# A change to a kernel

A Trainium2 kernel in Tile. Each change is traced through the code before it is run; then its result is given, and at the end why.

## The inputs

From the reference program:

~~~python
D_MODEL = 1024
BATCH = 1
SEQ = 512
DEPTH = 1
DEC_BATCH = 1
DEC_SEQ = 1024
PAST_LEN = 128
CONV_WIDTH = D_MODEL
CONV_KERNEL = 31
CONV_PAD = CONV_KERNEL // 2
SGU_WIDTH = D_MODEL
SGU_GROUPS = 8
SGU_GROUP_DIM = SGU_WIDTH // SGU_GROUPS
CHUNK = 128
RMS_EPS = 1e-6
LN_EPS = 1e-5
IN_COLS_LIST = [CONV_WIDTH, CONV_WIDTH, CONV_WIDTH, SGU_WIDTH, SGU_WIDTH, SGU_WIDTH, D_MODEL, D_MODEL]
IN_COLS = int(sum(IN_COLS_LIST))
IN_SPLITS = [int(v) for v in np.cumsum(IN_COLS_LIST)[:-1]]
kernel_name = "hybrid_conv_sgu_gated_encoder"
_first_inputs = setup_inputs
_narrow_inputs = setup_inputs
~~~

The reference program's inputs, by name, type and shape:

~~~text
x_prompt: float32 [1, 512, 1024]
x_sample: float32 [1, 1024, 1024]
c_prompt: float32 [1, 1024]
c_sample: float32 [1, 1024]
w_ada: float32 [1, 1024, 3072]
b_ada: float32 [1, 3072]
g_pre: float32 [1, 1024]
w_in: float32 [1, 1024, 8192]
conv_w: float32 [1, 31, 1024]
conv_b: float32 [1, 1024]
conv_ln_g: float32 [1, 1024]
conv_ln_b: float32 [1, 1024]
conv_proj: float32 [1, 1024, 1024]
sgu_ln_g: float32 [1, 1024]
sgu_ln_b: float32 [1, 1024]
sgu_ws: float32 [1, 8, 128, 128]
sgu_bs: float32 [1, 8, 128]
sgu_proj: float32 [1, 1024, 1024]
w_out: float32 [1, 1024, 1024]
g_post: float32 [1, 1024]
~~~

## The kernel

This version passes the check below. Parts that the changes do not touch are left out, as marked.

~~~python
from contextlib import ExitStack
import concourse.bass as bass
import concourse.tile as tile
from concourse import mybir
from concourse._compat import with_exitstack
F32 = mybir.dt.float32
F32R = mybir.dt.float32r
I32 = mybir.dt.int32
AF = mybir.ActivationFunctionType
ALU = mybir.AluOpType
P = 128
D = 1024
NK = 8
T = 512
KW = 31
PAD = 15
RMS_EPS = 1e-6
LN_EPS = 1e-5
WKW = T + 32
# ... lines 20 to 26 left out
LAG = 1.0
PLAIN = 5.25
PROD = PLAIN / 2
LEAD_LOAD = 4 * PLAIN
LEAD_SPLIT = 2.4 * PLAIN
class Step:
    def __init__(self, mm, a1=None, d1=None, a2=None, d2=None, pre=None, dur=PLAIN, need=None, act=0.6):
        self.mm, self.a1, self.d1, self.a2, self.d2, self.pre = mm, a1, d1, a2, d2, pre
# ... lines 35 to 42 stand in the diff
        self.j, self.i, self.k = j, i, 0
class Act:
    def __init__(self, a, b):
        self.t = [a, b]
    def hi(self, k):
        return self.t[k // 4][:, 0, k % 4, :]
    def lo(self, k):
        return self.t[k // 4][:, 1, k % 4, :]
@with_exitstack
def layer_kernel(ctx: ExitStack, tc, x_p, x_s, xt_p, xt_a, xt_b, par, w_blk, w_v, cproj, sproj, w_out, w_ada, w_gate, wsT, bs,
                 b_gate, g_post, y_p, y_s):
    nc = tc.nc
    cst = ctx.enter_context(tc.tile_pool(name="cst", bufs=1))
    s16 = ctx.enter_context(tc.tile_pool(name="s16", bufs=7))
    c8p = ctx.enter_context(tc.tile_pool(name="c8p", bufs=1))
    ring = ctx.enter_context(tc.tile_pool(name="ring", bufs=4))
    tp = ctx.enter_context(tc.tile_pool(name="tp", bufs=1))
# ... lines 60 to 70 stand in the diff
        return s16.tile([P, NK, T], F32, tag="s", name="S")
    def opnd():
        return s16.tile([P, 2, 4, T], F32R, tag="s", name="A")
    def c8():
        return c8p.tile([P, 4160], F32, tag="c8", name="c8")
    def new_act():
        return Act(opnd(), opnd())
# ... lines 78 to 83 left out
    clk = {"pe": 0.0, "dve": 0.0, "act": 0.0}
    def dv(cost, fn):
        fn()
        clk["dve"] += cost
    def dwait(t):
        clk["dve"] = max(clk["dve"], t)
    def ac(cost, fn):
        fn()
        clk["act"] = max(clk["act"], clk["dve"] + 0.1) + cost
        return clk["act"] + 0.15
    def until(t):
        while clk["dve"] < t:
            yield "wait"
    def load(dst, src):
        SP.dma_start(dst, src)
        return clk["dve"] + 5.0
# ... lines 100 to 133 left out
    GP.affine_select(out=ident, in_=ones, pattern=[[1, P]], compare_op=ALU.is_equal, fill=0.0,
                     base=0, channel_multiplier=-1)
# ... lines 136 to 141 left out
    steps = []
    starts = []
    ev = {}
    def at(t, kind, fn):
        ev.setdefault((t, kind), []).append(fn)
    def raw_tile():
        return ring.tile([P, D], F32, tag="raw", name="raw")
    def part_tile(n):
        return ring.tile([P, D], F32R, tag=n, name=n)
    live = {"raw": 0}
# ... lines 152 to 158 left out
    def unit_load(u):
        if u.raw is None:
            u.raw = raw_get(u.src)
    def load_some(s):
        while loadq and loadq[0][0] <= s and live["raw"] < 4:
            unit_load(loadq.pop(0)[1])
# ... lines 165 to 172 stand in the diff
            u.hi = part_tile("hi")
# ... lines 174 to 189 stand in the diff
    pe_items = []
    def poll(now):
        for it in list(pe_items):
# ... lines 193 to 196 left out
    def fill(t_end, n=1000):
        while clk["dve"] < t_end and n > 0 and bg:
            i = 0
            while i < len(bg):
# ... lines 201 to 203 left out
                elif r == "wait":
# ... lines 205 to 210 left out
    def force(gen, done):
        while not done():
            r = next(gen, None)
            if r is None:
                if gen in bg:
                    bg.remove(gen)
                assert done(), "the job ended early"
                return
            if r == "wait":
                clk["dve"] += 0.3
                poll(clk["dve"])
    class Tile:
        pass
    def pe_later(lag, cost, fn):
        box = {}
        def go(now):
            box["b"] = fn()
            box["t"] = now
        pe_items.append((clk["dve"] + lag, cost, go))
        return box
    def ready(box):
        while "b" not in box or clk["dve"] < box["t"] + 0.3:
            yield "wait"
    def parts(src):
        hi, lo = wk(dt=F32R), wk(dt=F32R)
        yield from until(ac(0.53, lambda: S.copy(hi, src)))
        dv(0.62, lambda: V.tensor_sub(lo, src, hi.bitcast(F32)))
        yield "op"
        return hi, lo
# ... lines 240 to 246 stand in the diff
        box = pe_later(LAG, 0.43, go)
        yield from ready(box)
        return box["b"]
    def sum_squares(get):
        q, sq, done = [], {}, {}
        def add(j):
            dwait(done[j])
            dv(0.62, lambda: V.tensor_add(q[j % 2], q[j % 2], sq.pop(j)))
# ... lines 255 to 269 left out
    def rstd_bcast(q, eps):
        b = yield from bcast_mean(q)
        v, y, tt, uu = wk(), wk(), wk(), wk()
        dv(0.62, lambda: V.tensor_scalar(v, b, eps, None, op0=ALU.add))
        yield "op"
        for c, f in rsqrt_ops(y, v, tt, uu, 0.73, 0.47):
            dv(c, f)
            yield "op"
        return y
# ... lines 279 to 285 stand in the diff
            while free and nxt < NK and nxt in t.hglu:
# ... lines 287 to 295 stand in the diff
                continue
            ch = active[0]
            if len(active) > 1 and ch is last:
                ch = active[1]
            win = hgs[ch.i][:, ch.k:ch.k + w]
            wt = prm[:, PC["conv_w"] + ch.j * KW + ch.k:PC["conv_w"] + ch.j * KW + ch.k + 1]
            acc = ch.acc
            if ch.k == 0:
                b = pc("conv_b", ch.j)
                dv(0.1 + 0.5 * w / 1000, lambda: V.tensor_scalar(acc, win, wt, b, op0=ALU.mult, op1=ALU.add))
            else:
                dv(0.13 + w / 960 + (0 if ch is not last else 0.12),
                   lambda: V.scalar_tensor_tensor(acc, in0=win, scalar=wt, in1=acc, op0=ALU.mult, op1=ALU.add))
            last = ch
            ch.k += 1
            if ch.k == KW:
                active.remove(ch)
                free.append(ch.i)
                out(ch.j, acc)
            yield "op"
    def ln_gen(t, acc):
# ... lines 317 to 328 left out
        s_ = yield from tree(lambda j: acc[j])
# ... lines 330 to 357 left out
    def mm_rows(banks, u, act, kc, rows=range(4)):
# ... lines 359 to 371 left out
    def mm_prod(dst, wh, wl, a, first, last):
        wh3 = wh.rearrange("p (k c) -> p k c", k=4)
        wl3 = wl.rearrange("p (k c) -> p k c", k=4)
        for k in range(4):
            hi, lo = a[:, 0, k, :], a[:, 1, k, :]
            st, sp = first and k == 0, last and k == 3
            PE.matmul(dst, lhsT=wh3[:, k, :], rhs=hi, start=st, stop=False, skip_group_check=True)
            PE.matmul(dst, lhsT=wh3[:, k, :], rhs=lo, start=False, stop=False, skip_group_check=True)
            PE.matmul(dst, lhsT=wl3[:, k, :], rhs=hi, start=False, stop=sp, skip_group_check=True)
    def add_step(st, *units):
# ... lines 382 to 389 stand in the diff
            box[0] = b
        st = add_step(Step(mm, a1, d1, a2, d2, pre, need=need), u)
        def quarter(b, wh, wl, q):
            box[0] = b
            mm_quarter(b, wh, wl, act(), q)
        st.quarter = quarter
        return st
    def split_act(act, k, src):
        hi, lo = act.hi(k), act.lo(k)
        def a():
            S.copy(hi, src["f"])
# ... lines 401 to 403 left out
    def put(dst, src):
        SP.dma_start(dst, src)
    def steps_v(t, need=None):
        for h in range(2):
# ... lines 408 to 416 stand in the diff
                        t.v = t.v_home()
                        t.bn = smp.tile([P, 4, 12], F32, tag="bn", name="bn", bufs=1)
                    for i in range(4):
                        S.activation(t.v[:, i, h * T:(h + 1) * T], banks[i], AF.Gelu_apprx_tanh)
                def d1(h=h):
                    for i in range(4):
                        dv(0.65, lambda: V.bn_stats(out=t.bn[:, i, h * 6:h * 6 + 6], in_=t.v[:, i, h * T:(h + 1) * T]))
                def d2(h=h):
# ... lines 425 to 432 left out
                    for i in range(4):
                        dv(0.65, lambda: V.tensor_scalar(t.v[:, i, :], t.v[:, i, :], mv[:, i, 0:1], r[:, i:i + 1],
                                                         op0=ALU.subtract, op1=ALU.mult))
                    if t.after_v:
                        t.after_v()
                last = kc == 3
# ... lines 439 to 445 stand in the diff
        return m
    def mix_out(mx, m, g):
        V.scalar_tensor_tensor(
            mx.rearrange("p (i q) -> p i q", i=4), in0=m.rearrange("p (i q) -> p i q", i=4),
            scalar=pc("sln_g", g), in1=bias_t[:, g:g + 1, :].to_broadcast([P, 4, P]),
            op0=ALU.mult, op1=ALU.add)
    def mul_m(t, co, b, s_, mB, src):
        f = wk()
        dv(0.66, lambda: V.tensor_mul(f, b, s_))
        dv(0.7, lambda: V.tensor_add(f, f, mB))
        src["f"] = f
    def steps_o(t, final, on_end=None):
        for h in range(2):
            banks = []
            for kc in range(4):
# ... lines 461 to 467 stand in the diff
                            for i in range(4):
                                for c in (1, 2, 3):
                                    mm_rows(banks, t.wl[c - 1], t.m, c, (i,))
                        return
                    mm_rows(banks, u, t.m, kc)
                def a1(h=h, kc=kc, banks=banks):
                    if kc == 3:
# ... lines 475 to 478 left out
                        for i in range(4):
                            S.activation(junk, banks[i], AF.Square, scale=1.0 / 32, accum_out=t.q[:, h, i:i + 1])
                def d1(h=h, kc=kc, banks=banks):
                    if kc == 3:
                        if h == 1 and final:
                            out_last(t, banks)
                            return
                        c = slice(h * T, h * T + T)
                        for i in range(4):
# ... lines 488 to 494 stand in the diff
                        t.o_begun = True
                    st.extra = start
# ... lines 497 to 500 left out
    def out_rstd(t, i0, n):
# ... lines 502 to 527 left out
    def prompt_steps(t):
        for j in range(NK):
            bv, bg_, st = {}, {}, {}
            def a1(st=st, bg_=bg_):
                st["s"] = wk()
                S.activation(st["s"], bg_[0], AF.Sigmoid)
            def d1(j=j, st=st, bv=bv):
                h = st["s"]
                dv(0.62, lambda: V.tensor_mul(h, bv[0], h))
# ... lines 537 to 544 stand in the diff
            def a1(g=g, b=b):
                if g == 0:
                    t.u = slot()
                S.activation(t.u[:, g, :], b[0], AF.Gelu_apprx_tanh)
            col_step(t, w_blk[24 + g], lambda: t.h, a1=a1, box=b)
        for g in range(NK):
            b, st, src = {}, {}, {}
            def pre(g=g, st=st):
                st["m"] = mix_mm(t, g)
                return 1.1
            def a1(b=b, st=st):
                st["z"] = wk()
                S.activation(st["z"], b[0], AF.Silu)
            def d1(g=g, st=st, src=src):
                if g == 0:
                    t.hB = new_act()
                mx = wk()
# ... lines 562 to 566 left out
            def a2(g=g, src=src):
                split_act(t.hB, g, src)[0]()
            def d2(g=g, src=src):
# ... lines 570 to 572 left out
        def gB(co):
            b = {}
            def a1():
# ... lines 576 to 578 left out
        def pB(co):
            b = {}
            def d1():
                if co == 0:
                    t.mB = slot()
                s_ = sg.pop(co)
# ... lines 585 to 587 left out
        for co in range(1, NK):
# ... lines 589 to 591 left out
        def gA(co):
            b = {}
            def a1():
# ... lines 595 to 598 left out
        def Z(j):
            b, st, src = {}, {}, {}
            def a1():
# ... lines 602 to 608 left out
            def d1():
# ... lines 610 to 613 left out
            def a2():
                split_act(t.hA, j, src)[0]()
            def d2():
                split_act(t.hA, j, src)[1]()
            col_step(t, w_blk[16 + j], lambda: t.h, a1=a1, d1=d1, a2=a2, d2=d2, box=b)
        for co in range(NK):
# ... lines 620 to 623 left out
        for co in range(NK):
            b, src = {}, {}
            def d1(co=co, b=b, src=src):
# ... lines 627 to 629 left out
            def a2(co=co, src=src):
                split_act(t.m, co, src)[0]()
            def d2(co=co, src=src):
                split_act(t.m, co, src)[1]()
            col_step(t, cproj[co], lambda: t.hA, d1=d1, a2=a2, d2=d2, box=b)
        steps_o(t, False)
    def prompt_conv(t):
        c = c8()
        hgs = [c[:, i * WKW:i * WKW + T + 2 * PAD] for i in range(3)]
        for h in hgs:
            dv(0.08, lambda: V.memset(h[:, 0:PAD], 0.0))
# ... lines 641 to 648 stand in the diff
    halves = (sa, sb)
    A = {}
    ud = {}
    s4d = {}
    def norm_gen(t):
        tiles = {}
        def fetch(j):
            if j < NK:
                x = wk()
                tiles[j] = (x, load(x, t.xt[:, j, :]))
# ... lines 659 to 668 left out
    def plain_gen(t, c, keep, place=lambda: True):
        tiles, acts = {}, {}
        def fetch(k):
            if k < 4:
                x = wk()
                tiles[k] = (x, load(x, t.xt[:, 4 * c + k, :]))
        def lo(k):
            kg = 4 * c + k
            x, t1 = acts.pop(k)
            yield from until(t1)
            dv(0.68, lambda: V.scalar_tensor_tensor(
                o[:, 1, k, :], in0=x, scalar=s_t[:, 1, kg:kg + 1], in1=o[:, 0, k, :].bitcast(F32),
                op0=ALU.add, op1=ALU.subtract))
            yield "op"
        while not place():
            yield "wait"
# ... lines 685 to 703 left out
    done = set()
    def norms():
# ... lines 706 to 708 left out
    def prep1():
        while "norms" not in done:
            yield "wait"
# ... lines 712 to 714 left out
    def prep2():
        while (1, 1) not in done:
            yield "wait"
        yield from plain_gen(sb, 0, done)
        while not t0.out_done:
            yield "wait"
        o = {n: opnd() for n in ("S3", "S2", "S1")}
        A.update(o)
        tiles = {}
        def fetch(k):
            if k < 4:
                r = {}
                for h, c in ((0, 0), (1, 0), (1, 1), (0, 1)):
                    x = wk()
                    r[h, c] = (x, load(x, ud[h, 4 * c + k]))
                tiles[k] = r
        fetch(0)
        for k in range(4):
# ... lines 733 to 741 left out
            def lo_(n, src, bias, t1):
                hi, lo = o[n][:, 0, k, :], o[n][:, 1, k, :]
                yield from until(t1)
                if bias is None:
                    dv(0.65, lambda: V.tensor_sub(lo, src, hi.bitcast(F32)))
                else:
                    dv(0.68, lambda: V.scalar_tensor_tensor(lo, in0=src, scalar=bias, in1=hi.bitcast(F32),
                                                            op0=ALU.add, op1=ALU.subtract))
                yield "op"
# ... lines 751 to 763 left out
    def prep3():
        while "S" not in done:
            yield "wait"
# ... lines 767 to 772 left out
        t1 = {}
# ... lines 774 to 784 left out
    def mix_gen(t):
# ... lines 786 to 790 left out
        for g in range(NK):
            ask(g + 1)
            box = boxes.pop(g)
            yield from ready(box)
            mx = wk()
# ... lines 796 to 798 left out
        t.mixed = True
    pairs = []
    def pair(src1, src2, finish):
        u1, u2 = Unit(src1, len(steps)), Unit(src2, len(steps))
        w = {}
        st = {}
        i0 = len(steps)
        def half(tl, i):
            return tl[:, i * T:(i + 1) * T]
        def prod(name, wt, i, opn, first, last, a1=None, d1=None, a2=None, need=None, act=0.6):
            def mm():
                if first:
                    st[name] = bank()
                mm_prod(st[name], half(w[wt][0], i), half(w[wt][1], i), A[opn], first, last)
            s_ = add_step(Step(mm, a1, d1, a2, dur=PROD, need=need, act=act))
            return s_
        def snap(name, of):
            def a1():
# ... lines 817 to 826 left out
            dv(0.68, lambda: V.tensor_add(st["u2"], st["Z"], st["u2"]))
# ... lines 828 to 835 left out
        prod("Y", "a", 1, (0, 1), True, True, d1=d_c11, a2=lambda: finish("C11", st), act=0.0)
        prod("X", "b", 0, "S2", False, False, a1=snap("u2", "X"), d1=times("C11"), need="S")
        prod("Z", "b", 1, "S1", True, False, a1=snap("s5", "Z"))
        prod("X", "c", 0, "S3", False, False, a1=snap("u3", "X"), d1=d_c22, a2=lambda: finish("C22", st))
        prod("Z", "c", 1, "S4", False, True, d1=d_c12, a2=lambda: finish("C12", st), need="S4", act=0.0)
        steps[-1].d2 = times("C22")
        prod("X", "d", 0, (1, 1), False, True, a1=lambda: finish("C21", st),
             d1=times("C12", "C21") or (lambda: finish("end", st)))
# ... lines 844 to 901 stand in the diff
        outs[name, h, j] = d
        put(d, src)
    def pair_func(name, func, j):
        def finish(what, st):
            if what in ("C11", "C22", "C12"):
                h, jj = {"C11": (0, j), "C12": (0, j + 1), "C22": (1, j + 1)}[what]
                x = st[what]
                S.activation(x, x, func)
                clk["act"] = max(clk["act"], clk["dve"]) + 0.6
                spill(name, h, jj, x)
            elif what == "C21":
                x = wk()
                S.activation(x, st["X"], func)
                spill(name, 1, j, x)
        return finish
    def pair_mul(name, func, other, j):
        box = {}
        where = {"C11": (0, j), "C12": (0, j + 1), "C22": (1, j + 1), "C21": (1, j)}
        def ask(what):
            x = wk()
            SP.dma_start(x, outs.pop((other,) + where[what]))
            box[where[what]] = x
        def finish(what, st):
            if what in ("C11", "C22", "C12"):
                x = st[what]
                S.activation(x, x, func)
                clk["act"] = max(clk["act"], clk["dve"]) + 0.6
                box[what] = x
            elif what == "C21":
                x = wk()
                S.activation(x, st["X"], func)
                box[what] = x
        def mul(what):
            x, o = box.pop(what), box.pop(where[what])
            dv(0.66, lambda: V.tensor_mul(x, x, o))
            spill(name, *where[what], x)
        finish.mul, finish.ask = mul, ask
        return finish
    def pair_glu(j):
        def finish(what, st):
# ... lines 942 to 945 left out
            elif what == "end":
                d = scratch(D)
                dv(0.66, lambda: V.tensor_mul(st["C12"], st["C12"], st["C11"]))
                put(d[:, 0:T], st["C12"])
                dv(0.66, lambda: V.tensor_mul(st["C22"], st["X"], st["C22"]))
                put(d[:, T:D], st["C22"])
                sm.hglu[j] = d
        return finish
    sm = Tile()
    sm.hglu = {}
    accd = {}
# ... lines 957 to 975 stand in the diff
        tt = 0
        for j in range(NK):
            tt = load(t.acc[j], accd[j][:, t.half * T:(t.half + 1) * T])
        yield from until(tt + 4.0)
        yield from ln_gen(t, t.acc)
        zs = {}
        def fetch(j):
# ... lines 983 to 1042 stand in the diff
            SP.dma_start(x, outs[name, t.half, co])
            t.gates[name, co] = x
    def post_B(t):
        for co in range(NK):
            b = {}
            def d1(co=co, b=b):
                if co == 0:
# ... lines 1050 to 1056 stand in the diff
            b, src = {}, {}
            def d1(co=co, b=b, src=src):
                if co == 0:
                    t.m = new_act()
                mul_m(t, co, b[0], t.gates.pop(("gA", co)), t.mB[:, co, :], src)
            def a2(co=co, src=src):
# ... lines 1063 to 1069 stand in the diff
    t0.v_home, t0.after_v = (lambda: tok(slot())), None
# ... lines 1071 to 1083 stand in the diff
        return tok(c8()[:, 0:NK * T].rearrange("p (k d) -> p k d", k=NK))
    def v_home_b():
        force(sa.mix, lambda: sa.mixed)
        return v_home()
    sa.v_home, sb.v_home = v_home, v_home_b
    def after(t):
        def go():
            start_bg(t, "mix", mix_then(t), first=True)
        return go
# ... lines 1093 to 1100 stand in the diff
        def both():
            if old:
                old()
            fn()
        steps[s].extra = both
    prompt_steps(t0)
    o_end = len(steps)
    p1, p2, p3 = prep1(), prep2(), prep3()
    also(t0.z_end - 1, lambda: bg.append(p1))
    also(o_end - 1, lambda: bg.append(p2))
    steps_v(sa, need=[(p1, (0, 0)), (p1, (0, 1))])
    steps_v(sb, need=[(p1, (1, 1)), (p2, (1, 0))])
    also(len(steps) - 1, lambda: bg.insert(0, p3))
# ... lines 1114 to 1146 stand in the diff
        if isinstance(need, str):
            if need == "S":
                force(p1, lambda: (1, 1) in done)
            force(gens[need], lambda: need in done)
        elif isinstance(need, list):
# ... lines 1152 to 1164 stand in the diff
        tstart.append(tt)
        tt += st.dur + (1.1 if st.pre else 0.0)
    def when(use, lead):
        s = use
        while s > 0 and tstart[s] > tstart[use] - lead:
            s -= 1
        return s
    NH = 7
    for s, st in enumerate(steps):
        for u in getattr(st, "units", ()):
# ... lines 1175 to 1188 stand in the diff
    def h_hi(t, k):
        S.activation(t.h.hi(k), t.x[k], AF.Identity, bias=s_t[:, t.g, k:k + 1])
    def h_lo(t, k):
        V.scalar_tensor_tensor(t.h.lo(k), in0=t.x[k], scalar=s_t[:, t.g, k:k + 1], in1=t.h.hi(k).bitcast(F32),
                               op0=ALU.add, op1=ALU.subtract)
    x0 = slot()
    for h in range(2):
        SP.dma_start(x0[:, 4 * h:4 * h + 4, :], t0.xt[:, 4 * h:4 * h + 4, :])
    t0.x = [x0[:, k, :] for k in range(NK)]
    raw = {}
# ... lines 1199 to 1206 left out
    def item_load(i):
# ... lines 1208 to 1211 left out
        live["raw"] += 1
        for c in range(4):
            q, j = divmod(4 * i + c, NH)
            SP.dma_start(qraw[i][:, 256 * c:256 * c + 256], steps[j].units[0].src[:, 256 * q:256 * q + 256])
    def item_split(i):
# ... lines 1217 to 1223 stand in the diff
        S.copy(qhi[i], qraw[i])
        V.tensor_sub(qlo[i], qraw[i], qhi[i].bitcast(F32))
        live["raw"] -= 1
# ... lines 1227 to 1229 left out
    for g in range(4):
        ada_load(0, g)
    item_load(1)
# ... lines 1233 to 1239 stand in the diff
    sc4 = smp.tile([P, NK, 4], F32, tag="sc4", name="sc4", bufs=1)
    sc4r = smp.tile([P, NK, 4], F32R, tag="sc4r", name="sc4r", bufs=1)
    V.memset(sc4, 0.0)
    S.activation(sc, cs, AF.Silu)
    S.copy(sc4[:, :, 0:2], sc)
    S.copy(sc4r[:, :, 0:2], sc)
# ... lines 1246 to 1261 left out
    t0.h = new_act()
    ast = new_act()
    mrow = {}
    def mod_split(q, g):
        a = ast.t[g // 2]
        ks = slice(2 * (g % 2), 2 * (g % 2) + 2)
        S.copy(a[:, 0, ks, :], raw[q, g])
# ... lines 1269 to 1275 stand in the diff
                PE.matmul(b, lhsT=sc4[:, k, :], rhs=raw[q, g][:, k - 2 * g, :], start=(k == 0), stop=(k == NK - 1))
            else:
                PE.matmul(b, lhsT=sc4r[:, k, :], rhs=ast.hi(k), start=(k == 0), stop=False)
                PE.matmul(b, lhsT=sc4r[:, k, :], rhs=ast.lo(k), start=False, stop=(k == NK - 1))
        if g == 3:
            r = wk()
            S.copy(r[0:4, :], b)
# ... lines 1283 to 1289 stand in the diff
        mtg = smp.tile([P, 2, 2, 2], F32, tag="mtg", name="mtg")
        S.copy(mts.rearrange("p m k f -> p (m k f)"), mt[:, 0:16])
        ks = slice(2 * q, 2 * q + 2)
        V.tensor_tensor(out=mtg, in0=mts[:, :, :, 0:2], in1=mts[:, :, :, 2:4], op=ALU.add)
        for g in range(2):
            V.tensor_tensor(out=s_t[:, g, ks], in0=mtg[:, 0, :, g], in1=p8("b_sh")[:, ks], op=ALU.add)
            V.tensor_tensor(out=a_t[:, g, ks], in0=mtg[:, 1, :, g], in1=bsc1[:, ks], op=ALU.add)
# ... lines 1297 to 1306 left out
    V.tensor_scalar(v0, b_ss, RMS_EPS, None, op0=ALU.add)
# ... lines 1308 to 1312 left out
    ubank = {}
    for q in range(4):
        for j in range(NH):
# ... lines 1316 to 1321 left out
            if j < 4 and q + 2 < 4:
                ada_load(q + 2, j)
            if j < 2 and q + 1 < 4:
# ... lines 1325 to 1331 stand in the diff
            if j in (1, 2) and q + 1 < 4:
                mod_mm(q + 1, 2 * j - 2)
                mod_mm(q + 1, 2 * j - 1)
# ... lines 1335 to 1343 left out
    V.tensor_tensor(out=s2_t, in0=s_t[:, 1, 0:4], in1=s_t[:, 1, 4:8], op=ALU.add)
    bsb = tp.tile([P, D], F32, tag="T34", name="bsb")
    SP.dma_start(wsT_t, wsT)
    SP.dma_start(bsb, bs.to_broadcast([P, D]))
    def bias_gen():
        for h in range(2):
            def go(h=h):
                b = bank()
                PE.matmul(b, lhsT=ones, rhs=wsT_t[:, 4 * h:4 * h + 4, :], start=True, stop=True)
                return b
            box = pe_later(25.0, 0.86, go)
            yield from ready(box)
            for i in range(4):
                gi = 4 * h + i
                dv(0.25, lambda: V.scalar_tensor_tensor(
                    bias_t[:, gi, :], in0=box["b"][:, i * P:(i + 1) * P], scalar=pc("sln_b", gi),
                    in1=bsb[:, gi * P:(gi + 1) * P], op0=ALU.mult, op1=ALU.add))
                yield "op"
    def gate_gen():
        G[0] = tp.tile([P, D], F32, tag="T12", name="G0")
        for c in range(2):
# ... lines 1365 to 1382 left out
            for g in range(2):
# ... lines 1384 to 1388 left out
                if g == 1:
                    gd[c] = scratch(T)
                    put(gd[c], o)
                yield "op"
    def early():
        while not t0.taps:
            yield "wait"
        yield from gate_gen()
        yield from norms()
# ... lines 1398 to 1404 stand in the diff
        evs.setdefault((max(s, NH), kind), []).extend((s, f) for f in fns)
    def events(s, kind):
        for _, f in sorted(evs.pop((s, kind), []), key=lambda e: e[0]):
            f()
    for s in range(NH, n + 1):
        p = steps[s - 1]
        st = steps[s] if s < n else None
# ... lines 1412 to 1424 left out
        if p.d1:
            dwait(pe0 + 0.7)
            p.d1()
        if p.a2:
            p.a2()
            clk["act"] = max(clk["act"], clk["dve"]) + 0.6
# ... lines 1431 to 1437 stand in the diff
            if clk["dve"] > t_need and clk["dve"] > clk["pe"] - st.dur:
                clk["pe"] = clk["dve"] + st.dur
                pe1 = clk["pe"]
            st.mm()
        load_some(s)
        if st is not None and st.extra:
# ... lines 1444 to 1452 left out
def _layout(np, i):
# ... lines 1454 to 1458 left out
    def halves(w):
# ... lines 1460 to 1469 left out
    out = dict(
        x_p=f["x_prompt"][0], x_s=f["x_sample"][0], par=par,
        xt_p=chan(f["x_prompt"][0]), xt_a=chan(f["x_sample"][0][:512]), xt_b=chan(f["x_sample"][0][512:]),
        w_blk=blocks(w_in), w_v=halves(w_in[:, 4096:5120]),
        cproj=blocks(f["conv_proj"][0]), sproj=blocks(f["sgu_proj"][0]), w_out=halves(f["w_out"][0]),
# ... lines 1475 to 1481 left out
def kernel(**inputs):
# ... lines 1483 to 1490 left out
    for name in _INS:
        a = lay[name]
        arrays[f"in_{name}_dram"] = a
        args.append(nc.dram_tensor(f"in_{name}_dram", a.shape, _mybir.dt.from_np(a.dtype), kind="ExternalInput").ap())
    for i, (shape, dtype) in enumerate(_OUTS):
        dt = _mybir.dt.from_np(_np.dtype(dtype))
        args.append(nc.dram_tensor(f"out_{i}_dram", shape, dt, kind="ExternalOutput").ap())
# ... lines 1498 to 1502 left out
~~~

## The check

Each version is built for the chip and then run in the instruction-level simulator with its race detector on. The run must end, and the outputs must be finite and agree with the reference within bounds. A version can fail by a data race, a semaphore race, a deadlock, NaN or inf, wrong values, a read of memory that it has not written, or a refusal by the build. The simulator fills memory that was never written with NaN and refuses most reads of bytes that still belong to an earlier tile. Tile gives a tile its slot at its first write; tiles of one tag take their slots in the order in which the code first writes them, while other ready work may be reordered; a deadlock over slots is found when the kernel is built. The race detector takes semaphore waits and drains, with what follows from them, as order. Queue order serves between TensorE's matmuls and transposes, except in the row-tile case below; on another engine it does not order a compute instruction's write after an earlier compute instruction's read, whatever the distance. It also counts as data races, when nothing orders them, two engines on one PSUM bank and 32-partition quadrant, reads included; two matmuls from different row tiles of one tiling mode into one bank and quadrant; and two Pool instructions in which different Q7 cores both read or both write the same 16 partitions, the cores being counted from each operand's start partition. A wait on an engine's compute instruction covers its earlier compute instructions. Most reads of SBUF or PSUM bytes last written under another tensor's name are refused, padding included.

## Change 1, to the kernel above

~~~diff
--- before.py
+++ after.py
@@ -35,8 +35,8 @@
         self.dur, self.need, self.act = dur, need, act
         self.extra = None
 class Unit:
-    def __init__(self, src, first, by_dma=True):
-        self.src, self.first, self.by_dma = src, first, by_dma
+    def __init__(self, src, first):
+        self.src, self.first = src, first
         self.raw = self.hi = self.lo = None
 class Chain:
     def __init__(self, j, i):
@@ -60,11 +60,19 @@
     wkp = ctx.enter_context(tc.tile_pool(name="wkp", bufs=11))
     smp = ctx.enter_context(tc.tile_pool(name="smp", bufs=3))
     dr = ctx.enter_context(tc.tile_pool(name="dr", bufs=1, space=bass.MemoryType.DRAM))
-    ps = ctx.enter_context(tc.tile_pool(name="ps", bufs=8, space=bass.MemoryType.PSUM))
+    ps = ctx.enter_context(tc.tile_pool(name="ps", bufs=4, space=bass.MemoryType.PSUM))
+    pd = ctx.enter_context(tc.tile_pool(name="pd", bufs=2, space=bass.MemoryType.PSUM))
     ctx.enter_context(tc.manual_schedule())
     V, S, PE, SP, GP = nc.vector, nc.scalar, nc.tensor, nc.sync, nc.gpsimd
     def bank():
         return ps.tile([P, T], F32, tag="b", name="b")
+    def double():
+        return pd.tile([P, 2 * T], F32, tag="b2", name="b2")
+    def four(more):
+        if not more:
+            return [bank() for _ in range(4)]
+        d = [double(), double()]
+        return [d[i // 2][:, (i % 2) * T:(i % 2) * T + T] for i in range(4)]
     def wk(n=T, dt=F32):
         return wkp.tile([P, T], dt, tag="wk", name="wk")[:, :n]
     def slot():
@@ -165,8 +173,8 @@
     def have(u):
         while u.raw is None:
             unit_load(loadq.pop(0)[1])
-    def lo_by_dma(lo, src):
-        GP.dma_start(lo.bitcast(F32), src, accum_op=ALU.add)
+    def rest(lo, x, hi):
+        GP.tensor_tensor(out=lo, in0=x, in1=hi.bitcast(F32), op=ALU.subtract)
     def unit_act(u):
         if u.hi is None:
             have(u)
@@ -174,16 +182,7 @@
             u.lo = part_tile("lo")
             S.copy(u.hi, u.raw)
             clk["act"] += 0.96
-            if u.by_dma:
-                S.activation(u.lo, u.raw, AF.Copy, scale=-1.0)
-                clk["act"] += 0.96
-                lo_by_dma(u.lo, u.raw)
-                u.raw = True
-                live["raw"] -= 1
-    def unit_dve(u):
-        if not u.by_dma and u.raw is not True:
-            r, h, w = u.raw, u.hi, u.lo
-            dv(1.14, lambda: V.tensor_sub(w, r, h.bitcast(F32)))
+            rest(u.lo, u.raw, u.hi)
             u.raw = True
             live["raw"] -= 1
     bg = []
@@ -240,7 +239,7 @@
     def bcast_mean(src):
         hi, lo = yield from parts(src)
         def go():
-            b = bank()
+            b = double()[:, 0:T]
             PE.matmul(b, lhsT=onemr, rhs=hi, start=True, stop=False)
             PE.matmul(b, lhsT=onemr, rhs=lo, start=False, stop=True)
             return b
@@ -279,7 +278,7 @@
     def start_bg(t, name, gen, first=False):
         setattr(t, name, gen)
         bg.insert(0, gen) if first else bg.append(gen)
-    def conv_gen(t, w, hgs, accs, out, ok=lambda j: 0.0):
+    def conv_gen(t, w, hgs, out):
         free, fetched, active = list(range(len(hgs))), [], []
         nxt, last = 0, None
         while nxt < NK or fetched or active:
@@ -287,9 +286,9 @@
                 i = free.pop(0)
                 fetched.append((Chain(nxt, i), load(hgs[i][:, PAD:PAD + w], t.hglu.pop(nxt))))
                 nxt += 1
-            while fetched and len(active) < 2 and max(fetched[0][1], ok(fetched[0][0].j)) <= clk["dve"]:
+            while fetched and len(active) < 2 and fetched[0][1] <= clk["dve"]:
                 ch = fetched.pop(0)[0]
-                ch.acc = accs(ch.j)
+                ch.acc = double()[:, 0:w]
                 active.append(ch)
             if not active:
                 yield "wait"
@@ -382,8 +381,8 @@
         steps.append(st)
         st.units = units
         return st
-    def col_step(t, src, act, a1=None, d1=None, d2=None, a2=None, pre=None, box=None, need=None, by_dma=True):
-        u = Unit(src, len(steps), by_dma)
+    def col_step(t, src, act, a1=None, d1=None, d2=None, a2=None, pre=None, box=None, need=None):
+        u = Unit(src, len(steps))
         def mm():
             b = bank()
             mm_cols(b, u, act())
@@ -408,9 +407,9 @@
             banks = []
             for kc in range(4):
                 u = Unit(w_v[h, kc], len(steps))
-                def mm(u=u, kc=kc, banks=banks):
+                def mm(u=u, h=h, kc=kc, banks=banks):
                     if kc == 0:
-                        banks[:] = [bank() for _ in range(4)]
+                        banks[:] = four(h == 1 and t is not t0)
                     mm_rows(banks, u, t.operand(), kc)
                 def a1(h=h, banks=banks):
                     if h == 0:
@@ -439,7 +438,7 @@
                 add_step(Step(mm, a1 if last else None, d1 if last else None, None, d2 if last else None,
                               act=2.2 if last else 0.0, need=need if h == 0 and kc == 0 else None), u)
     def mix_mm(t, g):
-        m = bank()
+        m = bank() if t is t0 else double()[:, 0:T]
         for i in range(4):
             PE.matmul(m[:, i * P:(i + 1) * P], lhsT=t.v[:, i, g * P:(g + 1) * P], rhs=wsT_t[:, g, :],
                       start=True, stop=True)
@@ -461,7 +460,7 @@
                 u = Unit(w_out[h, kc], len(steps))
                 def mm(u=u, h=h, kc=kc, banks=banks):
                     if kc == 0:
-                        banks[:] = [bank() for _ in range(4)]
+                        banks[:] = four(h == 1)
                     if final and h == 1 and kc >= 1:
                         t.wl.append(u)
                         if kc == 3:
@@ -488,7 +487,8 @@
                             dv(0.6, lambda: V.tensor_mul(t.o[:, i, c], banks[i], G[t.g][:, c]))
                         if h == 1:
                             bg.insert(0, out_gen(t))
-                st = add_step(Step(mm, a1, d1, act=2.3 if kc == 3 else 0.0), u)
+                st = add_step(Step(mm, a1, d1, act=2.3 if kc == 3 else 0.0,
+                                   need="norms" if t is t0 and h == 1 and kc == 0 else None), u)
                 if h == 0 and kc == 0:
                     def start():
                         out_load(t)
@@ -537,8 +537,8 @@
                 d = scratch(T)
                 put(d, h)
                 t.hglu[j] = d
-            col_step(t, w_blk[j], lambda: t.h, box=bv, by_dma=False)
-            col_step(t, w_blk[8 + j], lambda: t.h, box=bg_, a1=a1, d1=d1, by_dma=(j > 4))
+            col_step(t, w_blk[j], lambda: t.h, box=bv)
+            col_step(t, w_blk[8 + j], lambda: t.h, box=bg_, a1=a1, d1=d1)
         steps_v(t)
         for g in range(NK):
             b = {}
@@ -641,8 +641,9 @@
             dv(0.08, lambda: V.memset(h[:, PAD + T:], 0.0))
         a = slot()
         t.acc = [a[:, j, :] for j in range(NK)]
-        yield "op"
-        yield from conv_gen(t, T, hgs, lambda j: t.acc[j], lambda j, acc: None)
+        while not t.begun:
+            yield "wait"
+        yield from conv_gen(t, T, hgs, lambda j, acc: ac(0.53, lambda: S.copy(t.acc[j], acc)))
         t.taps = True
         yield from ln_gen(t, t.acc)
     sa, sb = Tile(), Tile()
@@ -844,58 +845,50 @@
         if ask:
             for i, what in ((1, ("C11",)), (3, ("C22",)), (4, ("C12", "C21"))):
                 steps[i0 + i].extra = lambda what=what: [ask(x) for x in what]
+        def gsub(o, x, y):
+            GP.tensor_tensor(out=o, in0=x, in1=y, op=ALU.subtract)
         def t12():
+            have(u1)
             have(u2)
             t_ = tp.tile([P, D], F32, tag="T12", name="T12")
             w["t12"] = t_
-            dv(0.65, lambda: V.tensor_sub(half(t_, 1), half(u2.raw, 0), half(u1.raw, 0)))
-            dv(0.65, lambda: V.tensor_sub(half(t_, 0), half(u2.raw, 1), half(t_, 1)))
+            gsub(half(t_, 1), half(u2.raw, 0), half(u1.raw, 0))
+            gsub(half(t_, 0), half(u2.raw, 1), half(t_, 1))
         def t34():
             t_ = tp.tile([P, D], F32, tag="T34", name="T34")
             w["t34"] = t_
-            dv(0.65, lambda: V.tensor_sub(half(t_, 0), half(u2.raw, 1), half(u2.raw, 0)))
-            dv(0.65, lambda: V.tensor_sub(half(t_, 1), half(u1.raw, 1), half(w["t12"], 0)))
+            gsub(half(t_, 0), half(u2.raw, 1), half(u2.raw, 0))
+            gsub(half(t_, 1), half(u1.raw, 1), half(w["t12"], 0))
             u1.raw = True
             live["raw"] -= 1
-        def neg(lo, src):
-            S.activation(lo, src, AF.Copy, scale=-1.0)
+        def both(n, x):
+            hi, lo = part_tile("hi"), part_tile("lo")
+            w[n] = (hi, lo)
+            S.copy(hi, x)
+            rest(lo, x, hi)
+            clk["act"] += 0.96
         def act_a():
-            have(u1)
-            hi, lo = part_tile("hi"), part_tile("lo")
-            w["a"] = (hi, lo)
-            S.copy(hi, u1.raw)
-            clk["act"] += 0.96
-        def dve_a():
-            hi, lo = w["a"]
-            dv(1.14, lambda: V.tensor_sub(lo, u1.raw, hi.bitcast(F32)))
+            both("a", u1.raw)
         def act_b():
-            hi, lo = part_tile("hi"), part_tile("lo")
-            w["b"] = (hi, lo)
-            neg(lo, w["t12"])
-            lo_by_dma(lo, w["t12"])
-            S.copy(hi, w["t12"])
-            clk["act"] += 1.92
+            both("b", w["t12"])
         def act_c():
             hi, lo = part_tile("hi"), part_tile("lo")
             w["c"] = (hi, lo)
             for i, s_ in ((0, half(w["t34"], 0)), (1, half(u2.raw, 1))):
-                neg(half(lo, i), s_)
-                lo_by_dma(half(lo, i), s_)
                 S.copy(half(hi, i), s_)
-            clk["act"] += 2.2
+                rest(half(lo, i), s_, half(hi, i))
+            clk["act"] += 1.1
             u2.raw = True
             live["raw"] -= 1
         def act_d():
             hi, lo = part_tile("hi"), part_tile("lo")
             w["d"] = (hi, lo)
             s_ = half(w["t34"], 1)
-            neg(half(lo, 0), s_)
-            lo_by_dma(half(lo, 0), s_)
             S.copy(half(hi, 0), s_)
-            clk["act"] += 1.1
-        pairs.append((i0, (u1, u2), ((i0, 5 * PROD, act_a), (i0 + 2, 5 * PROD, act_b),
-                                     (i0 + 4, 5 * PROD, act_c), (i0 + 6, 5 * PROD, act_d)),
-                      ((i0, 5 * PROD, t12), (i0, 5 * PROD, dve_a), (i0, 3 * PROD, t34))))
+            rest(half(lo, 0), s_, half(hi, 0))
+            clk["act"] += 0.55
+        pairs.append((i0, (u1, u2), ((i0, 5 * PROD, t12), (i0, 5 * PROD, act_a), (i0, 3 * PROD, t34),
+                                     (i0 + 2, 5 * PROD, act_b), (i0 + 4, 5 * PROD, act_c), (i0 + 6, 5 * PROD, act_d))))
     outs = {}
     def spill(name, h, j, src):
         d = scratch(T)
@@ -957,19 +950,20 @@
     def sample_conv():
         c = c8()
         W2 = D + 2 * PAD
-        hgs = [c[:, i * W2:(i + 1) * W2] for i in range(2)]
+        hgs = [c[:, i * W2:(i + 1) * W2] for i in range(3)]
         for h in hgs:
             dv(0.08, lambda: V.memset(h[:, 0:PAD], 0.0))
             dv(0.08, lambda: V.memset(h[:, PAD + D:], 0.0))
-        accs = [c[:, 2 * W2 + i * D:2 * W2 + (i + 1) * D] for i in range(2)]
-        free = [0.0, 0.0]
         def out(j, acc):
             accd[j] = scratch(D)
-            put(accd[j], acc)
-            free[j % 2] = clk["dve"] + 4.0
+            for i in range(2):
+                x = wk()
+                ac(0.53, lambda: S.copy(x, acc[:, i * T:(i + 1) * T]))
+                put(accd[j][:, i * T:(i + 1) * T], x)
         yield "op"
-        yield from conv_gen(sm, D, hgs, lambda j: accs[j % 2], out, lambda j: free[j % 2])
-        yield from late_ln(sa)
+        yield from conv_gen(sm, D, hgs, out)
+        for t in halves:
+            yield from late_ln(t)
     def late_ln(t):
         a = c8()
         t.acc = [a[:, j * T:(j + 1) * T] for j in range(NK)]
@@ -983,60 +977,50 @@
             if j < NK:
                 z = wk()
                 zs[j] = (z, load(z, outs["z", t.half, j]))
-        while ("z", t.half, NK - 1) not in outs or not t.hA_ok():
+        while ("z", t.half, NK - 1) not in outs:
             yield "wait"
         fetch(0)
-        fetch(1)
-        t.hA = new_act()
-        ready_, kept = {}, {}
+        ready_ = {}
         def silu(j):
             if j < NK:
                 ac_ = t.acc[j]
                 ready_[j] = ac(0.7, lambda: S.activation(ac_, ac_, AF.Silu, bias=pc("cln_b", j), scale=pc("cln_g", j)))
-        def lo_(j):
-            z, t1 = kept.pop(j)
-            yield from until(t1)
-            dv(0.62, lambda: V.tensor_sub(t.hA.lo(j), z, t.hA.hi(j).bitcast(F32)))
-            yield "op"
         silu(0)
         for j in range(NK):
-            fetch(j + 2)
+            fetch(j + 1)
             silu(j + 1)
             z, tt = zs.pop(j)
             yield from until(max(tt, ready_[j]))
             dv(0.62, lambda: V.tensor_mul(z, z, t.acc[j]))
-            kept[j] = (z, ac(0.53, lambda: S.copy(t.hA.hi(j), z)))
+            spill("hA", t.half, j, z)
             yield "op"
-            if j > 0:
-                yield from lo_(j - 1)
-        yield from lo_(NK - 1)
-        t.hA_done = True
-        if t is sa:
-            sb.conv = late_ln(sb)
-            bg.append(sb.conv)
-    def hB_gen(t):
-        xs = {}
+    def act_gen(t, name):
+        xs, kept = {}, {}
         def fetch(j):
             if j < NK:
                 x = wk()
-                xs[j] = (x, load(x, outs["hB", t.half, j]))
-        fetch(0)
-        fetch(1)
-        t.hB = new_act()
-        kept = {}
+                xs[j] = (x, load(x, outs[name, t.half, j]))
+        while (name, t.half, NK - 1) not in outs:
+            yield "wait"
+        for j in range(4):
+            fetch(j)
+        while not t.ok[name]():
+            yield "wait"
+        o = new_act()
+        t.acts[name] = o
         for j in range(NK + 1):
-            fetch(j + 2)
+            fetch(j + 4)
             if j < NK:
                 x, tt = xs.pop(j)
                 yield from until(tt)
-                kept[j] = (x, ac(0.53, lambda: S.copy(t.hB.hi(j), x)))
+                kept[j] = (x, ac(0.53, lambda: S.copy(o.hi(j), x)))
                 yield "op"
             if j > 0:
                 x, t1 = kept.pop(j - 1)
                 yield from until(t1)
-                dv(0.62, lambda: V.tensor_sub(t.hB.lo(j - 1), x, t.hB.hi(j - 1).bitcast(F32)))
+                dv(0.62, lambda: V.tensor_sub(o.lo(j - 1), x, o.hi(j - 1).bitcast(F32)))
                 yield "op"
-        t.hB_done = True
+        t.done.add(name)
     def gate_fetch(name, t, co):
         if co < NK:
             x = wk()
@@ -1050,7 +1034,7 @@
                     t.mB = slot()
                 s_ = t.gates.pop(("gB", co))
                 dv(0.62, lambda: V.tensor_mul(t.mB[:, co, :], b[0], s_))
-            st = col_step(t, sproj[co], lambda: t.hB, d1=d1, box=b, need=("hB", t) if co == 0 else None)
+            st = col_step(t, sproj[co], lambda: t.acts["hB"], d1=d1, box=b, need=("hB", t) if co == 0 else None)
             st.extra = lambda co=co: [gate_fetch("gB", t, c) for c in ((0, 1) if co == 0 else (co + 1,))]
     def post_A(t):
         for co in range(NK):
@@ -1063,7 +1047,7 @@
                 split_act(t.m, co, src)[0]()
             def d2(co=co, src=src):
                 split_act(t.m, co, src)[1]()
-            st = col_step(t, cproj[co], lambda: t.hA, d1=d1, a2=a2, d2=d2, box=b, need=("hA", t) if co == 0 else None)
+            st = col_step(t, cproj[co], lambda: t.acts["hA"], d1=d1, a2=a2, d2=d2, box=b, need=("hA", t) if co == 0 else None)
             st.extra = lambda co=co: [gate_fetch("gA", t, c) for c in ((0, 1) if co == 0 else (co + 1,))]
     t0 = Tile()
     t0.g, t0.xin, t0.xt, t0.yout = 0, x_p, xt_p, y_p
@@ -1071,13 +1055,13 @@
     for i, (t, xt) in enumerate(((sa, xt_a), (sb, xt_b))):
         t.half, t.g, t.xt = i, 1, xt
         t.xin, t.yout = x_s[i * T:(i + 1) * T], y_s[i * T:(i + 1) * T]
-        t.gates, t.hB_done, t.hA_done, t.mixed = {}, False, False, False
+        t.gates, t.acts, t.done, t.ok, t.gens, t.mixed = {}, {}, set(), {}, {}, False
     for t in (t0, sa, sb):
         t.hglu, t.xn, t.wl, t.o_begun, t.out_done = {}, 0, [], False, False
     t0.operand = lambda: t0.h
     sa.operand = lambda: Act(A[0, 0], A[0, 1])
     sb.operand = lambda: Act(A[1, 0], A[1, 1])
-    t0.taps = False
+    t0.taps = t0.begun = False
     G = {}
     gd = {}
     def v_home():
@@ -1093,8 +1077,8 @@
     def mix_then(t):
         yield from mix_gen(t)
         if t is sb:
-            sa.conv = sample_conv()
-            bg.append(sa.conv)
+            sm.conv = sample_conv()
+            bg.append(sm.conv)
     sa.after_v, sb.after_v = after(sa), after(sb)
     def also(s, fn):
         old = steps[s].extra
@@ -1114,33 +1098,39 @@
     gens = {"S": p2, "S4": p3}
     for j in range(NK):
         pair(w_blk[j], w_blk[8 + j], pair_glu(j))
-    for name, b0, fin in (("gB", 56, lambda j: pair_func("gB", AF.Sigmoid, j)),
-                          ("um", 24, lambda j: pair_mul("um", AF.Gelu_apprx_tanh, "mx", j)),
+    for name, b0, fin in (("um", 24, lambda j: pair_mul("um", AF.Gelu_apprx_tanh, "mx", j)),
                           ("hB", 40, lambda j: pair_mul("hB", AF.Silu, "um", j)),
                           ("z", 16, lambda j: pair_func("z", AF.Silu, j)),
+                          ("gB", 56, lambda j: pair_func("gB", AF.Sigmoid, j)),
                           ("gA", 48, lambda j: pair_func("gA", AF.Sigmoid, j))):
         for j in range(0, NK, 2):
             pair(w_blk[b0 + j], w_blk[b0 + j + 1], fin(j))
     s_end = len(steps)
-    also(s_end - 6, lambda: start_bg(sa, "hBg", hB_gen(sa), first=True))
+    marks = set()
+    def mark(s):
+        also(s, lambda: marks.add(s))
+        return lambda: s in marks
+    def start_act(t, name):
+        t.gens[name] = act_gen(t, name)
+        bg.insert(0, t.gens[name])
+    also(s_end - 9, lambda: start_act(sa, "hB"))
+    sa.ok["hB"] = mark(s_end - 6)
     post_B(sa)
-    also(s_end, lambda: start_bg(sb, "hBg", hB_gen(sb), first=True))
+    also(s_end, lambda: start_act(sb, "hB"))
+    sb.ok["hB"] = sa.ok["hA"] = lambda: True
     post_B(sb)
+    also(s_end + NK, lambda: start_act(sa, "hA"))
     def load_g1():
         G[1] = tp.tile([P, D], F32, tag="T12", name="G1")
         for c in range(2):
             SP.dma_start(G[1][:, c * T:(c + 1) * T], gd[c])
     also(len(steps) - NK, load_g1)
     post_A(sa)
+    also(len(steps) - 4, lambda: start_act(sb, "hA"))
     steps_o(sa, False)
     post_A(sb)
     steps_o(sb, True)
-    sa.hA_ok = lambda: sa.hBg_used
-    sa.hBg_used = False
-    def used():
-        sa.hBg_used = True
-    also(s_end, used)
-    sb.hA_ok = lambda: sa.o_begun
+    sb.ok["hA"] = lambda: sa.o_begun
     def meet(need):
         if need is None:
             return
@@ -1152,13 +1142,12 @@
             for gen, what in need:
                 force(gen, lambda: what in done)
         else:
-            kind, t = need
-            if kind == "hB":
-                force(t.hBg, lambda: t.hB_done)
-            else:
-                if t is sb:
-                    force(sa.conv, lambda: sa.hA_done)
-                force(t.conv, lambda: t.hA_done)
+            name, t = need
+            if name not in t.gens:
+                start_act(t, name)
+            if name == "hA" and (name, t.half, NK - 1) not in outs:
+                force(sm.conv, lambda: (name, t.half, NK - 1) in outs)
+            force(t.gens[name], lambda: name in t.done)
     tstart = []
     tt = 0.0
     for st in steps:
@@ -1175,14 +1164,11 @@
             if s >= NH:
                 loadq.append((when(s, LEAD_LOAD), u))
                 at(when(s, LEAD_SPLIT), "act", lambda u=u: unit_act(u))
-                at(when(s, LEAD_SPLIT), "dve", lambda u=u: unit_dve(u))
-    for i0, us, acts, dves in pairs:
+    for i0, us, acts in pairs:
         for u in us:
             loadq.append((when(i0, LEAD_LOAD + 2 * PROD), u))
         for s, lead, fn in acts:
             at(when(s, lead), "act", fn)
-        for s, lead, fn in dves:
-            at(when(s, lead), "dve", fn)
     loadq.sort(key=lambda e: e[0])
     def h_scale(t, k, y):
         V.scalar_tensor_tensor(t.x[k], in0=t.x[k], scalar=a_t[:, t.g, k:k + 1], in1=y, op0=ALU.mult, op1=ALU.mult)
@@ -1217,7 +1203,6 @@
         if i >= NG:
             u = steps[NH + i - NG].units[0]
             unit_act(u)
-            unit_dve(u)
             return
         qhi[i] = part_tile("hi")
         qlo[i] = part_tile("lo")
@@ -1233,7 +1218,9 @@
     for g in range(4):
         ada_load(1, g)
     item_load(2)
-    b_w = bank()
+    banks8 = four(True)
+    mbank = banks8[3]
+    b_w = mbank
     for i in range(12):
         PE.matmul(b_w[:, 0:P], lhsT=onem, rhs=ones, start=True, stop=True)
     cs = prm[:, PC["c"]:PC["c"] + 16].rearrange("p (k g) -> p k g", g=2)
@@ -1269,7 +1256,7 @@
         V.tensor_sub(a[:, 1, ks, :], raw[q, g], a[:, 0, ks, :].bitcast(F32))
     def mod_mm(q, g):
         if g == 0:
-            mrow[q] = bank()
+            mrow[q] = mbank
         b = mrow[q][0:4, :]
         for k in (2 * g, 2 * g + 1):
             if q == 0:
@@ -1283,7 +1270,7 @@
             mrow[q] = r
     def mod_cols(q):
         r = mrow.pop(q)
-        mt = bank()
+        mt = mbank
         for j in range(4):
             PE.transpose(mt[:, 4 * j:4 * j + 4], r[0:4, j * P:(j + 1) * P], ident[0:4, 0:4])
         mts = smp.tile([P, 2, 2, 4], F32, tag="mts", name="mts")
@@ -1325,7 +1312,7 @@
                 mod_split(q + 1, 2 * j)
                 mod_split(q + 1, 2 * j + 1)
             if q == 0:
-                ubank[j] = bank()
+                ubank[j] = bank() if j < 4 else banks8[j - 4]
             wh, wl = (w[u // 4][:, 256 * (u % 4):256 * (u % 4) + 256].rearrange("p (k c) -> p k c", k=2)
                       for w in (qhi, qlo))
             steps[j].quarter(ubank[j], wh, wl, q)
@@ -1398,7 +1385,11 @@
     clk["pe"] = clk["dve"] = 0.0
     bg.append(bias_gen())
     start_bg(t0, "conv", prompt_conv(t0))
-    bg.append(early())
+    def begin():
+        t0.begun = True
+    also(NH + 1, begin)
+    gens["norms"] = early()
+    bg.append(gens["norms"])
     n = len(steps)
     evs = {}
     for (s, kind), fns in ev.items():
@@ -1431,7 +1422,6 @@
         fill(pe1 - 1.5, 2)
         if p.d2:
             p.d2()
-        events(s, "dve")
         if st is not None:
             t_need = clk["dve"]
             meet(st.need)
~~~

### Trace

1. Hunks in order.
 - `Unit` and `col_step` lose `by_dma`.
 - Pool `ps` goes from 8 slots to 4. New pool `pd` has 2 slots of `[P, 2 * T]`. `double()` and `four()` are new.
 - `lo_by_dma` becomes `rest`, a Pool subtract; `unit_dve` goes.
 - `bcast_mean`, sample `mix_mm`, the h == 1 halves of sample `steps_v` and of every `steps_o`, the conv accumulators and the startup `mbank` move to `pd`.
 - `steps_o(t0)` h == 1 gets `need="norms"`; `prompt_conv` waits for `t0.begun`.
 - Pair preparation moves to Pool (`gsub`, `both`), tags T12, T34, hi, lo.
 - `sample_conv` gets three windows. `late_ln` spills hA to DRAM; `act_gen` replaces `hB_gen`. The pair order, `meet` and the event lists are rewired.

2. PSUM space. A `ps` tile is 512 × 4 = 2048 bytes, one bank; a `pd` tile is 4096 bytes, two banks. 4 × 1 + 2 × 2 = 8 banks, exactly the eight the Trainium skill's PSUM page gives. Each half from `four(True)` is one whole bank, so every matmul output stays within one bank. Space closes.

3. Are the Pool operands legal? `GP.tensor_tensor(out=lo, in0=x, in1=hi.bitcast(F32), op=ALU.subtract)` takes `u.raw`, T12, T34 and ring tiles, all SBUF. No PSUM operand reaches Pool. `hi` is written by `S.copy` before `rest`. In `act_d` only half 0 of hi and lo is written, and the printed product for "d" uses index 0. In pair preparation `t12` calls `have(u1)` and `have(u2)`, and comes before `act_a` in the same list. `t34` writes before `act_c` reads. Closed.

4. Conv accumulators in PSUM. `scalar_tensor_tensor(acc, in0=win, scalar=wt, in1=acc)` has one tensor input from PSUM, and fp32 output: legal on VectorE. The window offsets are 3 × 1054 = 3162 of 4160 columns. The first tap writes all `w` columns before any accumulate reads them. `out` copies by ScalarE, and Tile orders that copy after the last tap. Closed.

5. Startup on `mbank`. `banks8 = four(True)` takes both doubles. `b_w`, `mrow` and `mt` share `banks8[3]` in turn; each row is copied to SBUF before its transposes, and Tile tracks the reuse. `ubank[4..6]` are `banks8[0..2]`. Does the conv take a double while step 6 still has its result there? Step 6 is the value half of j = 3, read by step 7's d1, which runs at s = 8. `also(NH + 1, begin)` sets `begun` in step 8's extra, after that d1. Closed for the doubles.

6. Later users of `pd`. Prompt conv holds up to two doubles. `early` waits for `t0.taps` before `gate_gen` and `norms`, so their means come after the taps. `steps_o(t0)` h == 1 takes both doubles after `need="norms"`. For the samples, `v_home_b` forces `sa.mix` in a1 of sb's first half, before sb's second half takes both doubles. `sample_conv` starts only after sb's mix. A double held only for a VectorE read is no cycle by itself, since that read needs no later matmul. No printed line shows a cycle here; whether a `late_ln(sb)` mean could fall inside `steps_o(sa)` h == 1 depends on pacing not printed.

7. Users of `ps` that remain: column steps (one each), `steps_v(t0)` both halves (four), h == 0 halves (four), t0's mix, and `bias_gen`: `b = bank()` inside `go`, queued by `pe_later(25.0, 0.86, go)`. Can that fifth bank be asked for while a four-bank half is open?
 - After the reset to `clk["dve"] = 0.0`, `bias_gen` is appended first. Its first item is due at about 25.
 - `ready` adds 0.3, and the four evacuations cost 0.25 each; with the item's cost of 0.86 and the wait for a `poll` on top, h = 1 is queued a few µs after 26.3 and due a few µs after 51.3.
 - Steps 0 to 15 are the prompt GLU columns. The loop starts at s = 7, so steps 7 to 15 are nine steps of 5.25, ending at 47.25.
 - Steps 16 to 19 are `steps_v(t0)` h = 0, kc = 0 to 3, about 47.25 to 68.25.
 So h = 1's `go` falls near step 16 or 17, in the middle of the half.

8. State at that point. Step 16 ran `banks[:] = four(h == 1 and t is not t0)`, which is four `bank()` tiles, all four `ps` slots. `mm_rows` then writes them in each of four steps; their only printed readers are the Gelu activations, attached to the step with `last = kc == 3`. The bias matmul `PE.matmul(b, lhsT=ones, rhs=wsT_t[...])` first-writes a fifth tile of tag "b". It needs a release, the release needs the Gelu, the Gelu needs kc = 3's matmuls. Those are issued later on the same TensorE queue, whose written order `tc.manual_schedule()` fixes. The bias matmul blocks the very work that would free its slot: a cycle.

9. Would it escape? Bias h = 0 at about 25 meets only column banks, each freed by ScalarE or VectorE work that needs no TensorE work blocked behind the bias. For h = 1 to escape, step 16 would have to slip past the item's due time, or the item to the end of the half, about 64 to 68, before its h = 1 twin half refills the same four slots until about 89. In the printed code `clk["pe"]` moves on a forced `meet`, and none is set on steps 7 to 15. The bodies of `poll` and part of the main loop are left out, so the exact instant is an estimate, with a margin of some 4 µs on the near side. Under eight slots the fifth tile had room; the lag of 25 was harmless there.

10. DRAM and `act_gen`. `outs["hA", ...]` is spilled by `late_ln` before `act_gen` fetches it, with a wait on the last index; `meet` forces `sm.conv` first. `sb.ok["hB"]` and `sa.ok["hA"]` are true at once; operand slots then order through Tile. "um" now precedes "hB", and "gB" is moved before "gA"; `gate_fetch` reads both after the pairs. Closed.

11. Ranking. The bias bank under four `ps` slots is met first, in the prompt's value steps, and the clocks place it inside the open half. The doubles around `late_ln` are only possible. Everything else closes. The forecast is a slot deadlock found when the kernel is built, with doubt left by the unprinted pacing lines.

Verdict before the run: it deadlocks (chance of passing: 30 in 100).

### Result

The version deadlocked.

~~~text
DeadlockException: Deadlock detected!
Tile b_1064 (needed by I-1065, InstMatmult from kernel.py::1339) is waiting for a slot of tag 'b' (without tag= or offset=, a tile's tag is its name) of pool 'ps' (bufs=4); all of that tag's slots are held by b_1011, b_1012, b_1013, b_1014.
If the tiles on a line above must be live at the same time, raise bufs= for their tag or give some of them another tag.
  line 1488, in kernel: with _tile.TileContext(nc) as tc:
~~~

## Trying a fix

Steps 7 and 8 found it: b_1064, needed by I-1065 (the bias_gen matmul), is the fifth tile of tag 'b'; b_1011 to b_1014 fill ps's four slots. Its lag must end before step 16; a double would instead wait on open conv chains.

~~~diff
--- before.py
+++ after.py
@@ -1339,5 +1339,5 @@
                 PE.matmul(b, lhsT=ones, rhs=wsT_t[:, 4 * h:4 * h + 4, :], start=True, stop=True)
                 return b
-            box = pe_later(25.0, 0.86, go)
+            box = pe_later(5.0 if h else 25.0, 0.86, go)
             yield from ready(box)
             for i in range(4):
~~~

The first bias half stays near 25; the second now has a lag of 5 instead of 25, so it falls due well before step 16 takes four banks, and meets only column banks. The space total is unchanged. Left-out scheduling lines could shift the instant, but the margin is wide. The main risk is a later cycle in pool pd, around the layer norms or late_ln(sb), which this deadlock hid. Chance of passing: 77 in 100.

The patched version passed the check.

The run confirms that moving the second bias item clears the deadlock, and no slot cycle in `pd` appeared; the patched version was not run on a chip. It cures the fault for this schedule, adds no order and gives up no part of the change. "must end before step 16" is too strong: the matmul could also fall after the value halves, as long as it comes before the prompt's mix reads `bias_t`. A `need` on step 16 could enforce the order that the patch leaves to the modelled clock, whose polling and main-loop lines are partly left out. That a double would wait on conv chains was not tested.

## Why change 1 failed

The rule that decides the case is the build's: a tag of a pool has only `bufs` slots, and a further tile waits for a release that, where `manual_schedule` fixes a queue's order, must not depend on work behind it in the same queue. Before the change `bufs=8` left room for a fifth tile beside an open four-bank half, so the lag of 25 was harmless. Nothing else kept the two apart.

On a chip. The build stops while the instructions are being ordered, so no program exists and nothing reaches a chip.

The trace in hindsight. Steps 7 and 8 decided it, and both hold in their finding. Step 7 is false in "Users of `ps` that remain: column steps": its list omits the pair products, whose printed line is `st[name] = bank()`, and the startup's `bank() if j < 4`. The omission does not touch the finding. Step 10's "now" in ""um" now precedes "hB"" is wrong as an account of the change: "um" preceded "hB" and "gB" preceded "gA" before it too, and the diff only moves "gB" from first place to just before "gA"; its conclusion does not depend on that. Step 9's instant rested on left-out lines of `poll` and the main loop; the result settles that the collision occurs, but does not print its time. Step 6's doubt about a `late_ln(sb)` mean inside `steps_o(sa)` is settled as no failure in the patched version, which keeps those lines.

To carry over. When a change cuts a tag's slots, recompute when each delayed request for a tile of that tag falls due, and check whether it can land while every slot is held by tiles whose release needs work queued behind that request.
